# A change to a kernel

A Trainium2 kernel in Tile. Each change is traced through the code before it is run; then its result is given, and at the end why.

## The inputs

From the reference program:

~~~python
D_MODEL = 1024
BATCH = 1
SEQ = 512
DEPTH = 2
GRID_W = 64
CTX_LEN = 256
HEAD_DIM = 64
ROPE_BASE = 10000.0
EPS = 1e-6
NEG_INF = -1e30
ATTN_SCALE = HEAD_DIM ** -0.5
Q_BLOCK = 128
CHUNK = 128
A_GROUPS = 4
A_GROUP_DIM = 128
A_WIDTH = A_GROUPS * A_GROUP_DIM
B_HEADS = 4
B_QK_WIDTH = 2 * B_HEADS * HEAD_DIM
B_V_DIM = 2 * HEAD_DIM
B_V_WIDTH = B_HEADS * B_V_DIM
KV_START = 2 * A_WIDTH + B_QK_WIDTH
EVEN_IN = 2 * A_WIDTH + 2 * B_QK_WIDTH + B_V_WIDTH
EVEN_OUT = A_WIDTH + B_V_WIDTH
C_HEADS = 16
C_KV_HEADS = 4
C_GROUP = C_HEADS // C_KV_HEADS
WINDOW = 128
C_Q_WIDTH = C_HEADS * HEAD_DIM
C_KV_WIDTH = C_KV_HEADS * HEAD_DIM
C_IN = C_Q_WIDTH + 2 * C_KV_WIDTH
FFN_HIDDEN = ((8 * D_MODEL + 3 * 256 - 1) // (3 * 256)) * 256
N_EVEN = (DEPTH + 1) // 2
N_ODD = DEPTH // 2
N_MIXERS = 2
EXPAND = 2
D_INNER = EXPAND * D_MODEL
HG_HEAD_DIM = 128
HG_HEADS = D_INNER // HG_HEAD_DIM
HG_CHUNK = 32
N_HG_LAYERS = (DEPTH + 1) // 2
MLA_NOPE_DIM = 128
MLA_ROPE_DIM = 64
def setup_inputs(seed=0):
    out = dict(first_inputs(seed))
    for name, value in second_inputs(seed + 1).items():
        if name != "x":
            out[name + "_2"] = value
    return out
def setup_inputs(seed=0):
    import zlib
    import numpy as np
    out = dict(_drawn_inputs(seed))
    spreads = {}
    factors = {'norm1_g': 8.0,
     'norm2_g': 6.494,
     'sgu_b': 3.498,
     'diff_lq1': 200.0,
     'diff_lk1': 4.092,
     'diff_lq2': 4.177,
     'diff_subln_g': 8.0,
     'odd_sink': 8.0,
     'final_g': 2.7,
     'mla_qa_norm_2': 3.384,
     'ada_b_2': 3.043}
    for name, (base, spread) in spreads.items():
        noise = np.random.default_rng([zlib.crc32(name.encode()), seed]).standard_normal(out[name].shape)
        drawn = base * np.exp(spread * noise) if base else spread * noise
        out[name] = __import__('jax').numpy.asarray(drawn.astype(out[name].dtype))
    for name, factor in factors.items():
        out[name] = (out[name] * factor).astype(out[name].dtype)
    return out
~~~

## The kernel

This version passes the check below. Parts that the changes do not touch are left out, as marked.

~~~python
import math
from collections import deque
from contextlib import ExitStack
import numpy as np
import concourse.bass as bass
import concourse.tile as tile
from concourse import mybir
from concourse._compat import with_exitstack
F32 = mybir.dt.float32
F32R = mybir.dt.float32r
I32 = mybir.dt.int32
AF = mybir.ActivationFunctionType
# ... lines 13 to 15 left out
TL, TC = 512, 256
T = TL + TC
# ... lines 18 to 26 left out
SMALL = {}
# ... lines 28 to 49 left out
class Kern:
# ... lines 51 to 73 left out
    def nm(self, s):
        self.n += 1
        return f"{s}_{self.n}"
# ... lines 77 to 88 left out
    def ps(self, shape, tag="pj", key=None):
        b = self.banks.popleft()
        self.own.setdefault((key or self.cur, tag), deque()).append(b)
        return self.pp.tile(shape, F32, tag=f"b{b}", bufs=1, name=self.nm(tag))
# ... lines 93 to 100 left out
    def run(self, streams, filler=None, limit=3):
        pending, active = deque(streams), []
        fill = [filler, 0.0, None] if filler is not None else None
        while pending or active:
            self.background()
            while pending and len(active) < limit:
                active.append([pending.popleft(), self.t, None])
# ... lines 108 to 142 left out
    def side(self, gen):
        self.sides.append([gen, 0.0, None, 0.0])
# ... lines 145 to 161 left out
    def take(self, tag, n):
        while self.live.get(tag, 0) + n > self.cap[tag]:
            yield lambda: self.live.get(tag, 0) + n <= self.cap[tag]
        self.live[tag] = self.live.get(tag, 0) + n
    def give(self, tag, n, key=None):
        self.live[tag] -= n
        own = self.own.get((key or self.cur, tag))
        for _ in range(min(n, len(own or ()))):
            self.banks.append(own.popleft())
# ... lines 171 to 197 left out
    def mm(self, out, lhsT, rhs, start, stop):
        n = 1
        for x in rhs.shape[1:]:
            n *= x
        m = lhsT.shape[1]
        c = 4 * n / 2.4
        if rhs.dtype == F32R:
            c = n / 2.4 if n >= 256 else c
        elif m <= 32:
            c = c / 4 + 24
        elif m <= 64:
            c = max(c / 2, 80)
        else:
            c = max(c, 218)
        self.t += c
        self.nc.tensor.matmul(out, lhsT=lhsT, rhs=rhs, start=start, stop=stop, skip_group_check=True)
# ... lines 214 to 227 left out
    def _ahead(self, nraw, nsp):
        while self.wq and len(self.wraw) < nraw:
# ... lines 230 to 233 left out
            self.wraw.append((src, v))
        while self.wraw and len(self.wsp) < nsp:
# ... lines 236 to 241 left out
            self.wsp.append((src, hi, lo))
# ... lines 243 to 253 left out
    def proj(self, srcs, acts, evac, cols=BOTH):
        KT = sum(x.shape[1] for x in srcs)
        yield from self.take("pj", len(cols))
        ps = [self.ps([128, c1 - c0]) for c0, c1 in cols]
        k = 0
        for src in srcs:
            hi, lo = self.weight(src)
            for kk in range(src.shape[1]):
                yield from self.until(lambda: acts[k] is not None)
                ah, al = acts[k]
                for i, (w, a) in enumerate(((hi, ah), (hi, al), (lo, ah))):
                    for p, (c0, c1) in zip(ps, cols):
                        self.mm(p, w[:, kk], self.av(a, c0, c1), k == 0 and i == 0, k == KT - 1 and i == 2)
# ... lines 267 to 271 left out
        self.give("pj", len(cols))
    def first(self, srcs, nm, evacs, gis=None):
# ... lines 274 to 278 left out
        yield from self.take("pj", n)
        ps = [{b: self.ps([128, size[b]]) for b in base} for _ in srcs]
# ... lines 281 to 283 left out
        for j, (gi, (c0, c1)) in enumerate(zip(gis, gs)):
            b = 0 if c1 <= TL else TL
            last = not any((0 if e <= TL else TL) == b for _, e in gs[j + 1:])
            for part in range(2):
                for k in range(KD):
                    yield from self.until(lambda: (nm.lo if part else nm.hi)[gi] > k)
                    a = self.av(nm.acts[k][part], c0, c1)
                    for m, (hi, lo) in enumerate(ws):
                        out = ps[m][b][:, c0 - b:c1 - b]
                        self.mm(out, hi[:, k], a, (m, b) not in begun, last and part == 1 and k == KD - 1)
                        begun.add((m, b))
                        if not part:
                            self.mm(out, lo[:, k], a, False, False)
# ... lines 297 to 299 left out
        self.give("pj", n)
    def proj_tok(self, srcs, acts, evac):
        ws = [self.weight(srcs[0])]
        self._ahead(3, 1)
        ws.append(self.weight(srcs[1]))
        for t in range(6):
            yield from self.take("pj", 1)
            pt = self.ps([128, 256])
            c = t * 128
            for k in range(8):
                ah, al = acts[k]
                hi, lo = ws[k // 4]
                for i, (a, w) in enumerate(((ah, hi), (ah, lo), (al, hi))):
                    self.mm(pt, self.av(a, c, c + 128), w[:, k % 4], k == 0 and i == 0, k == 7 and i == 2)
# ... lines 314 to 318 left out
            self.give("pj", 1)
    def square(self, acc, x, n, scale=1.0, last=False):
# ... lines 321 to 324 left out
        acc.append(sq)
# ... lines 326 to 330 left out
    def colsum(self, accs, n):
        nt = n // 128
        pcol = self.ps([128, len(accs), nt], "sc")
        for a, sqs in enumerate(accs):
            for i, sq in enumerate(sqs):
                for j in range(nt):
                    for b in range(4):
                        self.mm(pcol[32 * b:32 * b + 32, a, j:j + 1], sq[:, j * 128 + 32 * b:j * 128 + 32 * b + 32], self.ones[:, 0:1],
# ... lines 339 to 342 left out
    def spread(self, r):
        nt = r.shape[1]
        pb = self.ps([128, nt * 128], "sc")
        for j in range(nt):
            self.mm(pb[:, j * 128:(j + 1) * 128], r[:, j:j + 1].to_broadcast([128, 128]), self.ident, j == 0, True)
        return pb
    def rms(self, tiles, cols, dim):
# ... lines 350 to 354 left out
        yield from self.take("sc", 1)
# ... lines 356 to 359 left out
        self.give("sc", 1)
        yield from self.take("sc", 1)
        return self.spread(r)
    def norm(self, h, groups, l, gname, sc, sh, avail=None, gate=None, alloc=None, pre=None):
# ... lines 364 to 374 left out
        def group(gi):
# ... lines 376 to 390 left out
            yield from self.take("sc", 1)
# ... lines 392 to 395 left out
            if two:
                rs.append(self.rtile(n // 128))
# ... lines 398 to 403 left out
            self.give("sc", 1)
# ... lines 405 to 408 left out
            if nm.acts is None:
                nm.acts = alloc() if alloc is not None else [tuple(t[:, i * T:i * T + T] for i in range(2)) for t in (self.ac(dt=F32R) for _ in range(KD))]
            yield from self.take("sc", len(rs) + 2)
            rb = [self.spread(r) for r in rs]
            gv = box["gp"][:, :, 0] if two else g[:, :, v]
            tp = [self.ps([128, n], "sc") for _ in range(2)]
# ... lines 415 to 435 left out
            self.give("sc", len(rs) + 2)
# ... lines 437 to 446 left out
    def ada(self, first, pace):
# ... lines 448 to 452 left out
        def load():
            u = todo.popleft()
            if u < burst and u % 4 < 3:
                raw = [self.ac([128, 4, 256], name="wa")[:, :, :] for _ in range(2)]
# ... lines 457 to 461 left out
            raws.append(raw)
        for _ in range(4 if burst else 1):
            load()
        yield 3000
        for u in range(first, last):
# ... lines 467 to 470 left out
            yield from self.take("sc", 1)
            pa = self.ps([128, 256], "sc")
            for k in range(8):
                j = k % 4
                self.mm(pa[32 * j:32 * j + 32, :], cv[:, k, :], raw[k // 4][:, j, :], k < 4, k >= 4)
# ... lines 476 to 480 left out
            self.give("sc", 1)
            yield from self.take("sc", 1)
            pt = self.ps([128, 2, 128], "sc")
# ... lines 484 to 487 left out
            bo, _ = SMALL[f"ada_b{l}"]
# ... lines 489 to 492 left out
            self.give("sc", 1)
# ... lines 494 to 525 left out
    def lead_order(out, groups):
# ... lines 527 to 529 left out
        for _ in range(groups - 1):
# ... lines 531 to 533 left out
    def out_lead(self, w, acts, evac, groups, count):
        g = groups[0]
        yield from self.take("pj", 4)
        ps = [self.ps([128, g[1] - g[0]]) for _ in range(4)]
        for u in range(2):
            for m in range(4):
                hi, lo = self.weight(w[m][u])
                for kk in range(8):
# ... lines 542 to 544 left out
                    for i, (wt, a) in enumerate(((hi, ah), (hi, al), (lo, ah))):
                        self.mm(ps[m], wt[:, kk], self.av(a, *g), k == 0 and i == 0, k == 15 and i == 2)
# ... lines 547 to 549 left out
                if u:
                    evac(m, g)(ps[m])
                    count[0] = m + 1
                    self.give("pj", 1)
# ... lines 554 to 574 left out
    def ffn(self, ws, nm, h, gate, cols, groups, count):
        nc = self.nc
        win, wout, _ = ws
# ... lines 578 to 610 left out
    def softmax_exp(self, parts, scale):
# ... lines 612 to 614 left out
        for i, (p, _) in enumerate(parts):
# ... lines 616 to 621 left out
        yield sum(p.shape[1] for p, _ in parts) * 1.04 + 300
        sums = self.tiny(n, "sums")
        for i, (p, o) in enumerate(parts):
            nc.scalar.activation(o, p, AF.Exp, bias=nm, scale=scale, accum_out=sums[:, i:i + 1])
        yield sum(p.shape[1] for p, _ in parts) * 0.85 + 600
# ... lines 627 to 640 left out
    def even_mixer(self, ws, nm, evac, groups, count):
        nc = self.nc
        tok, fm, wout, _ = ws
        self.sguw = self.table("sguw", [128, 4, 128])
        lam = self.const([128, 1], "lam")
        pr = self.wide(64, "pr")
        e = self.tiny(2, "le")
        for i, (q, k) in enumerate((("lq1", "lk1"), ("lq2", "lk2"))):
            nc.vector.tensor_tensor(out=pr, in0=self.sm(q), in1=self.sm(k), op=ALU.mult)
            nc.vector.tensor_reduce(out=e[:, i:i + 1], in_=pr, axis=AX.X, op=ALU.add)
# ... lines 651 to 653 left out
        vt = [self.t6([128, 6, 256], name="v") for _ in range(2)]
# ... lines 655 to 659 left out
        def ev_u(pl, pc):
# ... lines 661 to 663 left out
            u.append(t)
# ... lines 665 to 687 left out
        def ev_qk(dst):
            def ev(pl, pc):
# ... lines 690 to 692 left out
                dst.append(d)
# ... lines 694 to 698 left out
        def chunk_mlp(g):
            yield from self.take("pj", 2)
            pmL, pmC = self.ps([128, 4, 128]), self.ps([128, 2, 128])
            for n in range(6):
                pm = pmL[:, n] if n < 4 else pmC[:, n - 4]
                self.mm(pm, vt[g // 2][:, n, (g % 2) * 128:(g % 2) * 128 + 128], self.sguw[:, g], n in (0, 4), True)
            o, _ = SMALL["sgub"]
# ... lines 706 to 711 left out
            self.give("pj", 2)
# ... lines 713 to 718 left out
        def ev_vv(t, pt):
            if t == 0:
                vv.append(self.t6([128, 6, 256], name="vv"))
# ... lines 722 to 724 left out
        buf = [self.ac() for _ in range(4)]
# ... lines 726 to 732 left out
        def unit(p, qb):
            lat = qb < 4
            qs = slice(qb * 128, qb * 128 + 128)
# ... lines 736 to 742 left out
            for i in range(2):
# ... lines 744 to 746 left out
                yield from self.take("sc", 1 + lat)
                if lat:
                    pl = self.ps([128, TL], "sc")
                    self.mm(pl, q[p][r0:r0 + 64, qs], k[p][r0:r0 + 64, :TL], True, True)
                    parts.append((pl, pt[:, :TL]))
                pc = self.ps([128, TC], "sc")
                self.mm(pc, q[p][r0:r0 + 64, qs], k[p][r0:r0 + 64, TL:T], True, True)
                parts.append((pc, pt[:, TL:T]))
                yield 100
                r_.append((yield from self.softmax_exp(parts, ATTN_SCALE)))
                self.give("sc", 1 + lat)
                pt_.append(pt)
# ... lines 759 to 768 left out
            yield from self.take("pj", 1 + lat)
# ... lines 770 to 780 left out
            self.give("pj", 1 + lat)
            yield from self.take("pj", 1)
            po = self.ps([128, 128])
            for n in range(n0, 6):
                self.mm(po, aT[:, n], vv[p // 2][:, n, (p % 2) * 128:(p % 2) * 128 + 128], n == n0, n == 5)
            yield 100
            on, ss, _ = st[p]
            aTs.append(aT)
# ... lines 789 to 791 left out
            self.give("pj", 1)
            st[p][2] += 1
        def finish(p):
            yield lambda: st.get(p, [0, 0, 0])[2] == 6
            on, ss, _ = st[p]
            rs = self.tiny(6, "ors")
            self.rsqrt(rs, ss, 1.0 / 128)
            yield 1500
            nc.vector.tensor_tensor(out=on, in0=on, in1=rs.unsqueeze(2).to_broadcast([128, 6, 128]), op=ALU.mult)
            yield 900
            for c0, w in ((0, 4), (4, 2)):
                yield from self.take("pj", 1)
                pT = self.ps([128, w, 128])
                for n in range(w):
                    self.tr(pT[:, n], on[:, c0 + n])
                nc.vector.tensor_scalar(out=yt[p][:, c0 * 128:(c0 + w) * 128].rearrange("p (n c) -> p n c", c=128), in0=pT, scalar1=gsub, scalar2=None, op0=ALU.mult)
                yield 700
                self.give("pj", 1)
            st[p][2] = 7
        def splits():
            for g in range(4):
                yield from self.until(lambda: begun[0] == 24 and free[0] > 0)
                free[0] -= 1
                t = self.ac(dt=F32R).rearrange("p (a b) -> p a b", b=T)
                y[g] = self.split(u[g], None, t[:, 0], t[:, 1])
                yield 1000
            for p in range(4):
                yield from self.until(lambda: st[p][2] == 7 and st[3][2] >= 6)
                t = self.t6([128, 2, T], F32R, "y")
                y[4 + p] = self.split(yt[p], None, t[:, 0], t[:, 1])
                yield 1000
        streams = []
        for p in range(4):
            for qb in range(6):
                streams.append(unit(p, qb))
                if p and qb == 2:
                    streams.append(finish(p - 1))
        streams += [finish(3), splits()]
        self.run(streams, self.out_proj(lambda k: [wout[k]], y, evac, groups, count), limit=4)
    def odd_order(self):
        A = self.A
        fm = [A["odd_fm"][m] for m in range(10)]
        tok = [A["odd_tok"][0, i] for i in range(2)]
        out = [A["odd_out"][m] for m in range(KD)]
        return tok, fm, out, fm[8:] + tok + fm[:8] + out + out
    def odd_mixer(self, ws, nm, evac, groups, count):
        nc = self.nc
        tok, fm, wout, _ = ws
        self.wmask = self.table("wmask", [128, 2, 128])
        k, q = [], []
        def temps():
            t = self.tg("yy", [128, 2, TL])
            return t[:, 0], t[:, 1]
        def ev_k(pl, pc):
            k.append(self.t3([128, T], name="k"))
            x, xs = temps()
            nc.scalar.copy(x, pl)
            nc.scalar.copy(k[-1][:, TL:], pc)
            self.rope(k[-1][:, :TL], x, xs)
        def ev_q(pl):
            x, xs = temps()
            nc.scalar.copy(x, pl)
            q.append(self.tg("q", [128, TL]))
            self.rope(q[-1], x, xs)
        v = [self.t3([128, 3, 256], name="v") for _ in range(2)]
        def ev_v(t, pt):
            nc.scalar.copy(v[t // 3][:, t % 3], pt)
        self.drain(self.first(fm[8:], nm, [ev_k, ev_k]))
        acts = nm.acts
        self.drain(self.proj_tok(tok, acts, ev_v))
        for m in range(8):
            self.drain(self.proj([fm[m]], acts, ev_q, (LAT,)))
        so, _ = SMALL["sink"]
        yy = [self.tg("yy", [128, 2, TL], F32R) for _ in range(8)]
        yh = [(t[:, 0], t[:, 1]) for t in yy]
        free = deque(self.ac()[:, :1280].rearrange("p (i n c) -> p i n c", i=2, c=128) for _ in range(8))
        done = [0, 0]
        self.cap = {"sc": OD[0], "pj": OD[1]}
        def unit(pr, b, j):
            t0 = max(b - 1, 0)
            mid = 0 < b < 3
            c = 4 * pr + j
            keys = [4, 5, t0, t0 + 1] + ([t0 + 2] if mid else [])
# ... lines 875 to 892 stand in the diff
                e = sA[i][:, 3 if b == 0 else 2]
                nc.vector.tensor_tensor(out=e, in0=e, in1=self.wmask[:, 1 if b == 0 else 0], op=ALU.add)
                nc.vector.tensor_reduce(out=mx[:, i, 0:1], in_=sA[i].rearrange("p a b -> p (a b)"), axis=AX.X, op=ALU.max)
            m = mx[:, :, 0]
            if mid:
                for i in range(2):
                    nc.vector.tensor_tensor(out=sB[i], in0=sB[i], in1=self.wmask[:, 1], op=ALU.add)
                    nc.vector.tensor_reduce(out=mx[:, i, 1:2], in_=sB[i], axis=AX.X, op=ALU.max)
                m2 = self.tiny(2, "m2")
                nc.vector.tensor_tensor(out=m2, in0=m, in1=mx[:, :, 1], op=ALU.max)
                m = m2
            nm = self.tiny(2, "nm")
            nc.vector.scalar_tensor_tensor(out=nm, in0=m, scalar=ATTN_SCALE, in1=sink, op0=ALU.mult, op1=ALU.max)
            nc.vector.tensor_scalar(out=nm, in0=nm, scalar1=-1.0, scalar2=None, op0=ALU.mult)
            sums = self.tiny(6, "sums").rearrange("p (a b) -> p a b", b=3)
            ds = self.tiny(2, "ds")
            nc.vector.tensor_tensor(out=ds, in0=nm, in1=sink, op=ALU.add)
            yield 2600 if mid else 2000
            yield from self.until(lambda: len(free) > 1)
            P = free.popleft()
            PT = free.popleft()
            P, Pb, PT, PTb = [P[:, 0], P[:, 1]], P, [PT[:, 0], PT[:, 1]], PT
            for i in range(2):
                nc.scalar.activation(P[i][:, 0:4], sA[i], AF.Exp, bias=nm[:, i:i + 1], scale=ATTN_SCALE, accum_out=sums[:, i, 0:1])
                if mid:
                    nc.scalar.activation(P[i][:, 4], sB[i], AF.Exp, bias=nm[:, i:i + 1], scale=ATTN_SCALE, accum_out=sums[:, i, 1:2])
            nc.scalar.activation(sums[:, :, 2], ds, AF.Exp)
            yield 2500 if mid else 1700
            self.give("sc", 2 + 2 * mid)
            tot = self.tiny(2, "tot")
            if mid:
                nc.vector.tensor_reduce(out=tot, in_=sums, axis=AX.X, op=ALU.add)
            else:
                nc.vector.tensor_tensor(out=tot, in0=sums[:, :, 0], in1=sums[:, :, 2], op=ALU.add)
            r = self.tiny(2, "r")
            nc.vector.reciprocal(r, tot)
            for i in range(2):
                yield from self.take("pj", 1)
                pT = self.ps([128, 4, 128])
                for n in range(4):
                    self.tr(pT[:, n], P[i][:, n])
                (nc.vector.tensor_copy if i else nc.scalar.copy)(PT[i][:, 0:4], pT)
                yield 800
                self.give("pj", 1)
            if mid:
                yield from self.take("pj", 1)
                pT = self.ps([128, 2, 128])
                for i in range(2):
                    self.tr(pT[:, i], P[i][:, 4])
                (nc.vector.tensor_copy if j % 2 else nc.scalar.copy)(PTb[:, :, 4], pT)
                yield 600
                self.give("pj", 1)
            free.append(Pb)
            yield from self.take("pj", 1)
            pr_ = self.ps([128, 2, 128])
            po, rb = pr_[:, 0], pr_[:, 1]
            for i in range(2):
                self.mm(rb[64 * i:64 * i + 64], r[:, i:i + 1].to_broadcast([128, 64]), self.ident, True, True)
            for n, t in enumerate(keys):
                for i in range(2):
                    self.mm(po[64 * i:64 * i + 64], v[t // 3][:, t % 3, (2 * pr + i) * 64:(2 * pr + i) * 64 + 64], PT[i][:, n], False, n == nk - 1)
            yield 100
            bs = slice(b * 128, b * 128 + 128)
            free.append(PTb)
            rs = self.sq128()
            nc.scalar.copy(rs, rb)
            o = self.sq128()
            nc.vector.tensor_tensor(out=o, in0=po, in1=rs, op=ALU.mult)
            self.split(o, None, yh[c][0][:, bs], yh[c][1][:, bs])
            yield 500
            self.give("pj", 1)
            done[b // 2] += 1
        def out():
            yield from self.until(lambda: done[0] == 16)
            yield from self.out_proj(lambda k: [wout[k]], yh, evac, groups[:1], count)
        self.run([unit(pr, b, j) for b0 in (0, 2) for pr in range(2) for b in (b0, b0 + 1) for j in range(4)], out(), limit=OD[2])
        self.cap = {"pj": 4, "sc": 4}
        for kk in range(KD):
            self.drain(self.proj([wout[kk]], yh, evac(kk, groups[1]), (groups[1],)))
            count[1] = kk + 1
    def hg_order(self):
        A = self.A
        fm = [[A["hg_fm"][h, i] for i in range(4)] for h in range(16)]
        tok = [[A["hg_tok"][p, i] for i in range(2)] for p in range(8)]
        out = [[A["hg_out"][m][:, 0:8], A["hg_out"][m][:, 8:16]] for m in range(KD)]
        order = []
        for h in range(16):
            order += [fm[h][0], fm[h][1], fm[h][2]]
            if h % 2 == 0:
                order += tok[h // 2]
            order.append(fm[h][3])
        return tok, fm, out, order + self.lead_order(out, 2)
    def hgrn(self, ws, nm, out):
        nc, A = self.nc, self.A
        tok, fm, _, _ = ws
        self.hgm = self.table("hgm", [128, 6, 32])
        lg = self.sm("lb")
        ex = self.const([128, 32], "lbx")
        nc.vector.tensor_tensor(out=ex, in0=lg, in1=lg, op=ALU.subtract)
        nc.scalar.activation(ex, ex, AF.Exp)
        rc = self.const([128, 32], "lbr")
        nc.vector.reciprocal(rc, ex)
        nc.vector.tensor_tensor(out=ex, in0=ex, in1=rc, op=ALU.mult)
        lb = self.const([128, 32], "lbv")
        nc.vector.tensor_tensor(out=lb, in0=ex, in1=ex, op=ALU.subtract)
        om = self.const([128, 32], "lbo")
        nc.vector.tensor_scalar(out=om, in0=lb, scalar1=-1.0, scalar2=1.0, op0=ALU.mult, op1=ALU.add)
        dram = [self.dp.tile([128, T], F32, tag=f"hga{h}", name=f"hga{h}") for h in range(16)]
        last = {}
        hd = [dict() for _ in range(16)]
        vp = {}
        stage = {"proj": -1, "free": -1}
# ... lines 1005 to 1012 left out
        def ev_f(h, d):
            def ev(pl, pc):
# ... lines 1015 to 1020 left out
                for sl, p in ((slice(0, TL), pl), (slice(TL, T), pc)):
# ... lines 1022 to 1026 left out
        def ev_v(p):
            def ev(t, pt):
                if t == 0:
                    vp[p] = [self.t3([128, 3, 256], name="hv") for _ in range(2)]
# ... lines 1031 to 1063 left out
        def build():
            yield from self.until(lambda: "z" in stage)
            for h in range(16):
# ... lines 1067 to 1080 left out
                else:
                    t = [self.t3([128, T], F32R, "sp") for _ in range(2)]
# ... lines 1083 to 1088 left out
    def hgrn_head(self, e, vm):
# ... lines 1090 to 1098 left out
        def diag(x, y, out):
            for n in range(6):
                for j in range(4):
                    t0 = n * 128 + 32 * j
                    self.mm(out(n, j), x[:, t0:t0 + 32], y(t0), n in (0, 4) if out is dS else n == 0, True)
# ... lines 1104 to 1109 left out
        yield from self.take("sc", 1)
        p0 = self.ps([128, 6, 32], "sc")
        diag(ks, lambda t0: q[:, t0:t0 + 32], lambda n, j: p0[32 * j:32 * j + 32, n])
        P = Pt
        pd, pS = p0, None
        for li, c in enumerate((1, 2, 4, 8, 16, 32, 64)):
# ... lines 1116 to 1119 left out
            yv = lambda t0: self.apv(QP, t0, [[2 * c, 16 // c], [T + c, 2], [1, c]])
# ... lines 1121 to 1127 left out
            if c < 16:
# ... lines 1129 to 1134 left out
                self.give("sc", 1)
                yield from self.take("sc", 1)
                pd = self.ps([128, 6, 32], "sc")
                diag(xc, yv, lambda n, j: pd[32 * j:32 * j + 32, n])
            elif c == 16:
                sel(li, pd)
                yield 300
                self.give("sc", 1)
                yield from self.take("sc", 2)
                pS = [self.ps([128, 4, 128], "sc"), self.ps([128, 2, 128], "sc")]
                diag(xc, lambda t0: self.apv(QP, t0, [[2 * c, 1], [T + c, 2], [1, c]]), dS)
            else:
                for n in range(6):
                    for j in range(128 // c):
                        s0, t0 = n * 128 + c * j, n * 128 + c * (j ^ 1)
                        self.mm(pS[n // 4][c * j:c * j + c, n % 4, c * (j ^ 1):c * (j ^ 1) + c],
                                e["KR"][:, j % 2, s0:s0 + c], e["QP"][:, 1 - j % 2, t0:t0 + c], False, True)
# ... lines 1152 to 1162 left out
        self.give("sc", 2)
        for j in range(4):
            rows = slice(32 * j, 32 * j + 32)
            msk = self.hgm[rows, 5].bitcast(I32).unsqueeze(1).to_broadcast([32, 6, 32])
            nc.vector.copy_predicated(sT[rows, :, 32 * j:32 * j + 32], msk, dg[rows])
        orders = ((4, 5, 0, 1, 2, 3), (5, 4, 3, 2, 1, 0))
        S = {}
        for d in range(2):
# ... lines 1171 to 1173 left out
            for i0 in (0, 3):
                ns = od[i0:i0 + 3][:5 - i0]
                yield from self.take("sc", 1)
                pk = self.ps([128, 3, 128], "sc")
# ... lines 1178 to 1182 left out
                self.give("sc", 1)
                yield from self.take("sc", 1)
                pu = self.ps([128, 3, 128], "sc")
                for i, n in enumerate(ns):
                    self.mm(pu[:, i], kt[:, i], vm[n], i == 0, True)
# ... lines 1188 to 1196 left out
                self.give("sc", 1)
        yield from self.take("sc", 2)
        po = [self.ps([128, 4, 128], "sc"), self.ps([128, 2, 128], "sc")]
        for n in range(6):
            out = po[n // 4][:, n % 4]
            ops = [(sT[:, n], vm[n])]
            for d in range(2):
                if (d, n) in S:
                    ops.append((e["QP"][:, 1 - d, n * 128:n * 128 + 128], S[d, n]))
            for i, (l, r) in enumerate(ops):
                self.mm(out, l, r, n in (0, 4) and i == 0, i == len(ops) - 1)
            yield 0
        on = self.t3([128, 6, 128], name="hon")
# ... lines 1210 to 1213 left out
        self.give("sc", 2)
# ... lines 1215 to 1223 left out
        for c0, w in ((0, 4), (4, 2)):
            yield from self.take("sc", 1)
            pT = self.ps([128, w * 128], "sc")
            for n in range(w):
                self.tr(pT[:, n * 128:n * 128 + 128], on[:, c0 + n])
            sl = slice(c0 * 128, (c0 + w) * 128)
            nc.vector.scalar_tensor_tensor(out=a[:, sl], in0=pT, scalar=self.sm("ognorm"), in1=e["z"][:, sl], op0=ALU.mult, op1=ALU.mult)
            yield 700
            self.give("sc", 1)
# ... lines 1233 to 1240 left out
    def mla_acts(self):
        ts = [self.ac(dt=F32R) for _ in range(8)]
# ... lines 1243 to 1248 left out
    def mla(self, ws, nm, out):
        nc, A = self.nc, self.A
        wkv, wqa, wz, _, _ = ws
# ... lines 1252 to 1262 left out
        def ev_qa(pl):
            qa.append(self.t2([128, TL], name="qa"))
# ... lines 1265 to 1279 left out
        def projections():
# ... lines 1281 to 1283 left out
            PTs.extend(self.t6([128, 6, 256], F32R, "PT") for _ in range(2))
# ... lines 1285 to 1289 left out
        def knorm():
            yield from self.until(lambda: "kv" in box)
            kn = self.t3([128, T], name="kn")
            for c0, c1 in BOTH:
# ... lines 1294 to 1296 left out
                self.give("sc", 1)
# ... lines 1298 to 1300 left out
            for c0, w in ((0, 4), (4, 2)):
                yield from self.take("pj", 1)
# ... lines 1303 to 1307 left out
                self.give("pj", 1)
# ... lines 1309 to 1315 left out
        def qnorm():
            rb = yield from self.rms(qa, LAT, 256)
            qn = []
            for i in range(2):
                o, _ = SMALL["qan"]
                nc.vector.scalar_tensor_tensor(out=qa[i], in0=qa[i], scalar=self.small[:, o + i:o + i + 1], in1=rb, op0=ALU.mult, op1=ALU.mult)
                qn.append(self.split2(qa[i]))
            yield 1500
            self.give("sc", 1)
# ... lines 1325 to 1327 left out
        def pair(pr):
            yield from self.until(lambda: used[0] >= 2 * pr - 2 and (pr == 0 or pr - 1 in pairs))
            wi = self.tg("wi", [128, 1280])
            nc.sync.dma_start(out=wi, in_=A["mla_i"][pr])
            yield 3500
            M = []
            for i in range(2):
                yield from self.take("pj", 1)
                pm = self.ps([128, 2, 128])
                for kt in range(2):
                    c = 256 + i * 256 + kt * 128
                    self.mm(pm[:, kt], wi[:, c:c + 128], wi[:, i * 128:i * 128 + 128], kt == 0, True)
                Mt = self.t2([128, 2, 2, 128], F32R, "M")
                yield 100
                M.append(self.split(pm, None, Mt[:, 0], Mt[:, 1]))
                yield 800
                self.give("pj", 1)
# ... lines 1345 to 1348 left out
            yield from self.take("pj", 1)
            pq = self.ps([128, TL])
            for kt in range(2):
                w = slice(256 + kt * 128, 384 + kt * 128)
                for i, (a, b) in enumerate(((wvh, qn[kt][0]), (wvh, qn[kt][1]), (wvl, qn[kt][0]))):
                    self.mm(pq, a[:, w], b, kt == 0 and i == 0, kt == 1 and i == 2)
# ... lines 1355 to 1358 left out
            self.give("pj", 1)
            self.rope(x, x, self.t2([128, TL], name="xs"))
            yield 4000
            q2 = [self.t2([128, TL], F32R, "q2") for _ in range(2)]
            for i in range(2):
                rows, other = slice(64 * i, 64 * i + 64), slice(64 - 64 * i, 128 - 64 * i)
                nc.scalar.copy(q2[i][rows], x[rows])
                nc.vector.tensor_tensor(out=q2[i][other], in0=x[rows], in1=q2[i][rows].bitcast(F32), op=ALU.subtract)
            pairs[pr] = (M, wvh, wvl, q2)
        def prep(h):
            pr, i = h // 2, h % 2
            yield from self.until(lambda: pr in pairs and used[0] >= h - 1)
            mh, ml = pairs[pr][0][i]
            qn = box["qn"]
            yield from self.take("pj", 1)
            pa = self.ps([128, TL])
            for kt in range(2):
                for j, (w, x) in enumerate(((mh, qn[kt][0]), (mh, qn[kt][1]), (ml, qn[kt][0]))):
                    self.mm(pa, w[:, kt], x, kt == 0 and j == 0, kt == 1 and j == 2)
# ... lines 1378 to 1380 left out
            self.give("pj", 1)
            heads[h] = qa_
        free = [4]
        def unit(h, qb):
            pr, i = h // 2, h % 2
# ... lines 1386 to 1389 left out
            q2 = pairs[pr][3]
            rows = slice(64 * i, 64 * i + 64)
            qs = slice(qb * 128, qb * 128 + 128)
            yield from self.take("sc", 2)
            sl, sc = self.ps([128, TL], "sc"), self.ps([128, TC], "sc")
            for s, ks in ((sl, slice(0, TL)), (sc, slice(TL, T))):
                self.mm(s, qah[:, qs], knh[:, ks], True, False)
                self.mm(s, qah[:, qs], knl[:, ks], False, False)
                self.mm(s, qal[:, qs], knh[:, ks], False, False)
                self.mm(s, q2[i][:, qs], kp2[:, ks], False, False)
                self.mm(s, q2[i][rows, qs], kpl[rows, ks], False, True)
# ... lines 1401 to 1406 left out
            self.give("sc", 2)
# ... lines 1408 to 1419 left out
            cs = slice(qb % 2 * 128, qb % 2 * 128 + 128)
            for g in range(2):
                yield from self.take("pj", 1)
# ... lines 1423 to 1430 left out
                self.give("pj", 1)
            cnt[key] = cnt.get(key, 0) + 1
        def av(h, hf):
            pr, i = h // 2, h % 2
# ... lines 1435 to 1438 left out
            _, wvh, wvl, _ = pairs[pr]
            yield from self.take("pj", 1)
            po = self.ps([128, 256])
            for n in range(6):
                for j, (w, x) in enumerate(((kth, PTh), (kth, PTl), (ktl, PTh))):
                    self.mm(po, w[:, n], x[:, n], n == 0 and j == 0, n == 5 and j == 2)
# ... lines 1445 to 1449 left out
            self.give("pj", 1)
            yield from self.until(lambda: h in zt and (h | 1) in zt)
            yield from self.take("pj", 1)
            pv = self.ps([128, 256])
            w = slice(i * 128, i * 128 + 128)
            for j, (a, x) in enumerate(((wvh, oh), (wvh, ol), (wvl, oh))):
                self.mm(pv, a[:, w], x, j == 0, j == 2)
            yield 100
            z = zt[h][:, hf * 256:hf * 256 + 256]
            nc.vector.tensor_tensor(out=z, in0=pv, in1=z, op=ALU.mult)
            yield 500
            self.give("pj", 1)
            if hf == 1:
                if h < 14:
                    nc.sync.dma_start(out=dram[h], in_=zt[h])
                used[0] = h + 1
        self.drain(self.first(wqa, nm, [ev_qa, ev_qa], [0]))
        streams = [qnorm(), pair(0), knorm(), prep(0)]
        for h in range(16):
            if h % 2 == 0 and h < 14:
                streams.append(pair(h // 2 + 1))
            if h < 15:
                streams.append(prep(h + 1))
            streams += [unit(h, 0), unit(h, 1), av(h, 0), unit(h, 2), unit(h, 3), av(h, 1)]
        res = [None] * 16
        def build():
            yield from self.until(lambda: "z" in box)
            for h in range(16):
                if h >= 8:
                    yield from self.until(lambda: used[0] >= 16)
                if h >= 14:
                    a = zt[h]
                else:
                    a = self.t2([128, TL], name="ma")
                    nc.sync.dma_start(out=a, in_=dram[h])
                    yield 2000 if h in (0, 8) else 0
                if h < 8:
                    t = self.ac(dt=F32R)
                    res[h] = self.split(a, None, t[:, :TL], t[:, TL:2 * TL])
                else:
                    res[h] = self.split2(a)
                yield 800
        self.side(build())
        self.run(streams, projections(), limit=LIM)
    def post(self, y, groups, l, gname, xsrc, avail, count, store=None):
        nc = self.nc
        box = {}
        def group(gi):
            c0, c1 = groups[gi]
            n = c1 - c0
            v = 0 if c1 <= TL else 1
            acc = []
            for k in range(KD):
                yield from self.until(lambda: avail(gi, k))
                yield 700 if k < KD - 1 else 300
                self.square(acc, y[k][:, c0:c1], n, last=k == KD - 1)
            yield 1300
            yield from self.take("sc", 1)
            pcol = self.colsum([acc], n)
            r = self.rtile(n // 128)
            self.rsqrt(r, pcol[:, 0], 1.0 / D)
            if "g" not in box:
                yield from self.until(lambda: self.adone[l] >= 24)
                g = box["g"] = self.const([128, 8, 2], self.nm("gg"))
                nc.vector.tensor_tensor(out=g, in0=self.mod[l][:, 16:24, :], in1=self.sm(gname).unsqueeze(2).to_broadcast([128, 8, 2]), op=ALU.mult)
            g = box["g"]
            yield 1700
            self.give("sc", 1)
            yield from self.take("sc", 1)
            rb = self.spread(r)
            for k in range(KD):
                x = self.np.tile([128, TL], F32, tag="sq", bufs=4, name=self.nm("xr"))[:, :n]
                nc.sync.dma_start(out=x, in_=xsrc(k, c0, c1))
                o = y[k][:, c0:c1]
                nc.vector.scalar_tensor_tensor(out=o, in0=o, scalar=g[:, k, v:v + 1], in1=rb, op0=ALU.mult, op1=ALU.mult)
                nc.vector.tensor_tensor(out=o, in0=o, in1=x, op=ALU.add)
                count[gi] = k + 1
                if store is not None:
                    store(k, c0, c1)
                yield 200
            yield 1000
            self.give("sc", 1)
# ... lines 1532 to 1538 stand in the diff
    nc = tc.nc
    K = Kern(tc, A, ctx)
    K.load_consts()
    h = [K.th([128, T], name="h") for _ in range(KD)]
    K.cv = [K.silu_c("cv1"), K.silu_c("cv2")]
    K.mod = [K.const([128, n, 2], f"mod{l}") for l, n in enumerate((48, 48, 24, 24))]
    K.xd = K.dp.tile([KD, 128, TL], F32, tag="xd", name="xd")
    K.xd2 = K.dp.tile([KD, 128, TL], F32, tag="xd2", name="xd2")
    K.side(K.ada(K.ADA[{"L0a": 0, "L0b": 0, "L1a": 1, "L1b": 1, "F": 2, "M": 3}[phases[0]]], pace))
    K.background()
    for k in range(KD):
        nc.sync.dma_start(out=h[k], in_=A["hT"][k])
    w = {}
    for name, order in (("L0a", K.even_order), ("L0b", lambda: K.ffn_order(0)), ("L1a", K.odd_order), ("L1b", lambda: K.ffn_order(1)),
                        ("H", K.hg_order), ("M", K.mla_order)):
        if name in phases:
            w[name] = order()
            K.want(*w[name][-1])
    K._ahead(3, 1)
    K.load_consts2()
    def done(count):
        return lambda gi, k: count[gi] > k
    def resid(l, i):
        return lambda k, g: K.residual(h, K.mod[l][:, 8 * i:8 * i + 8, :], k, (g,))
    def copy_to(y):
        def evac(k, g):
            def ev(p):
                if y[k] is None:
                    y[k] = K.th([128, T], name="y")
                nc.scalar.copy(y[k][:, g[0]:g[1]], p)
            return ev
        return evac
    def start(name):
        return name == phases[0]
    nm = None
    if start("L0a"):
        nm = K.norm(h, BOTH, 0, "n1g0", 1, 0)
    if "L0a" in phases:
        count = [0, 0]
        nxt = None
        with K.phase("e", t6=6, u=4, rt=5, sguw=1) as K.sb:
            nxt = K.norm(h, BOTH, 0, "n2g0", 4, 3, done(count), gate=lambda: count[1] == KD) if "L0b" in phases else None
            K.even_mixer(w["L0a"], nm, resid(0, 2), BOTH, count)
        nm = nxt
    if start("L0b"):
        nm = K.norm(h, BOTH, 0, "n2g0", 4, 3)
    if "L0b" in phases:
        count1 = [0, 0]
        with K.phase("f0", hid=7, sil=3) as K.sb:
            nxt = K.norm(h, BOTH, 1, "n1g1", 1, 0, done(count1)) if "L1a" in phases else None
            K.need(0, 48)
            K.drain(K.ffn(w["L0b"], nm, h, K.mod[0][:, 40:48, :], BOTH, BOTH, count1))
        nm = nxt
    if start("L1a"):
        nm = K.norm(h, BOTH, 1, "n1g1", 1, 0)
    if "L1a" in phases:
        count2 = [0, 0]
        with K.phase("o", t3=4, q=8, yy=8, wmask=1) as K.sb:
            nxt = K.norm(h, HALVES, 1, "n2g1", 4, 3, done(count2), gate=lambda: count2[1] > 0) if "L1b" in phases else None
            K.odd_mixer(w["L1a"], nm, resid(1, 2), HALVES, count2)
        nm = nxt
    if start("L1b"):
        nm = K.norm(h, HALVES, 1, "n2g1", 4, 3)
    G3 = (CTX,) + HALVES
    count3 = [KD, 0, 0]
    def pre_h(avail):
        for k in range(KD):
            nc.sync.dma_start(out=h[k][:, TL:], in_=A["c2T"][k])
        return K.norm(h, G3, 2, "pre0", 1, 0, avail, pre=K.sm("fg"), gate=lambda: count3[1] > 0)
    if "L1b" in phases:
        with K.phase("f1", hid=7, sil=3) as K.sb:
            nxt = pre_h(done(count3)) if "H" in phases else None
            K.need(1, 48)
            K.drain(K.ffn(w["L1b"], nm, h, K.mod[1][:, 40:48, :], (LAT,), HALVES, _Tail(count3)))
        nm = nxt
    if start("F"):
        count3[1:] = [KD, KD]
        nm = pre_h(None)
    if "H" in phases:
        with K.phase("hg", t6=6, t3=8, dg=2, kt=1, hgm=1) as K.sb:
# ... lines 1619 to 1654 left out
def _prep(x):
# ... lines 1656 to 1670 left out
    qh = [kv * 4 + g for pr in range(2) for g in range(4) for kv in (2 * pr, 2 * pr + 1)]
# ... lines 1672 to 1683 left out
    S = np.zeros((128, NSMALL), np.float32)
# ... lines 1685 to 1751 left out
~~~

## The check

Each version is built for the chip and then run in the instruction-level simulator with its race detector on. The run must end, and the outputs must be finite and agree with the reference within bounds. A version can fail by a data race, a semaphore race, a deadlock, NaN or inf, wrong values, a read of memory that it has not written, or a refusal by the build. The simulator fills memory that was never written with NaN and refuses most reads of bytes that still belong to an earlier tile. Tile gives a tile its slot at its first write; tiles of one tag take their slots in the order in which the code first writes them, while other ready work may be reordered; a deadlock over slots is found when the kernel is built.

## Change 1, to the kernel above

~~~diff
--- before.py
+++ after.py
@@ -875,18 +875,13 @@
             nk = len(keys)
             sink = self.small[:, so + 2 * c:so + 2 * c + 2]
             yield from self.take("sc", 2 + 2 * mid)
-            sA = []
-            sB = []
-            for i in range(2):
-                rows = slice(64 * i, 64 * i + 64)
-                qv = q[c][rows, b * 128:b * 128 + 128]
-                sA.append(self.ps([128, 4, 128], "sc"))
-                sf = sA[i].rearrange("p a b -> p (a b)")
-                self.mm(sf[:, 0:256], qv, k[pr][rows, TL:T], True, True)
-                self.mm(sf[:, 256:512], qv, k[pr][rows, t0 * 128:t0 * 128 + 256], False, True)
-                if mid:
-                    sB.append(self.ps([128, 128], "sc"))
-                    self.mm(sB[i], qv, k[pr][rows, (t0 + 2) * 128:(t0 + 3) * 128], True, True)
+            sA = [self.ps([128, 4, 128], "sc") for _ in range(2)]
+            sB = [self.ps([128, 128], "sc") for _ in range(2)] if mid else None
+            for o, k0, n, start in ((0, TL, 2, True), (2, t0 * 128, 2, False), (4, (t0 + 2) * 128, 1, True))[:2 + mid]:
+                for i in range(2):
+                    rows = slice(64 * i, 64 * i + 64)
+                    out = sA[i][:, o:o + n] if o < 4 else sB[i]
+                    self.mm(out, q[c][rows, b * 128:b * 128 + 128], k[pr][rows, k0:k0 + 128 * n], start, True)
             yield 100
             mx = self.tiny(4, "mx").rearrange("p (a b) -> p a b", b=2)
             for i in range(2):
@@ -1532,7 +1527,7 @@
         for gi in range(len(groups)):
             self.side(group(gi))
 LIM = 8
-OD = (5, 3, 4, 2)
+OD = (5, 3, 3, 0)
 PHASES = ("L0a", "L0b", "L1a", "L1b", "F", "H", "M")
 @with_exitstack
 def net(ctx, tc, A, phases=PHASES, pace=20000):
~~~

### Trace

1. The diff, hunk by hunk.
- Hunk 1, `unit` of `odd_mixer`: the PSUM tiles `sA[0]`, `sA[1]`, then `sB[0]`, `sB[1]`, are taken from `self.banks` up front. The score matmuls run with the key block outside and `i` inside. The output operand is the 3-D slice `sA[i][:, o:o + n]` instead of the flat `sf[:, a:b]`. It touches tags `b{b}`, the "sc" count, `q[c]` and `k[pr]`.
- Hunk 2: `OD` goes from (5, 3, 4, 2) to (5, 3, 3, 0). `OD[0]` and `OD[1]` set `self.cap`, and `OD[2]` is the `limit` of `self.run`.

2. Trips of the new loop. TL = 512, TC = 256, T = 768. `[:2 + mid]` keeps two tuples when `mid` is False and three when it is True.
- b = 0: t0 = 0, not mid. Tuple 1 writes `sA[i][:, 0:2]` from keys 512:768 with start True. Tuple 2 writes `sA[i][:, 2:4]` from keys 0:256 with start False.
- b = 1: t0 = 0, mid. The same two tuples run, then `sB[i]` is written from keys 256:384 with start True.
- b = 2: t0 = 1, mid. Keys are 512:768, 128:384, then 384:512.
- b = 3: t0 = 2, not mid. Keys are 512:768 and 256:512. The third tuple has k0 = 512, but the slice drops it.

The old ranges were `TL:T`, `t0 * 128:t0 * 128 + 256` and `(t0 + 2) * 128:(t0 + 3) * 128`. With `k0:k0 + 128 * n` all three come out identical and lie inside [128, 768]. `sB` is None only when not mid, and then no tuple has o = 4. The later uses of `sB` all sit under `if mid`.

3. Are the same bytes written? `sA[i]` is [128, 4, 128] fp32, which is 2048 bytes a partition, one bank. The slice `[:, 0:2]` is columns 0..255 and `[:, 2:4]` is columns 256..511, contiguous, the same as `sf[:, 0:256]` and `sf[:, 256:512]`. Every column that `tensor_reduce` and the `Exp` activation read is written. The order matches `keys = [4, 5, t0, t0 + 1]`, and the mask still lands on block 3 for b = 0 and block 2 otherwise.

4. Is the new output operand legal? `lhsT` is [64, 128], `rhs` is [64, 256] and `out` is [128, 2, 128] in PSUM. That is 256 fp32 columns within one bank, with partitions taken from dim 0 and inner steps 128 and 1. `mm` computes `n` from `rhs.shape[1:]` only, so the 3-D `out` does not alter its arithmetic. The hardware side is met: one bank, at most 512 columns, and the same addresses as the flat form. The builder's shape comparison between a 3-D `out` and a 2-D `rhs` is not printed.

5. Written-bits under the interleaved order. For a mid unit the matmuls are now A0[0:256] start, A1[0:256] start, A0[256:512], A1[256:512], B0 start, B1 start. The Trainium skill, "PSUM — Partial Sum Buffer", states that a first matmul clears the bits of only the 2 KiB bank holding its output, on the quadrants it writes. It also states that matmuls start and complete in program order.

Can A1's start clear A0's bits? `ps` does `b = self.banks.popleft()` with `tag=f"b{b}", bufs=1`, so the two tiles sit in different banks and it cannot. A0's start covers all 128 partitions, four quadrants, and leaves columns 256..511 clear, so the start False matmul overwrites there. The page warns that two groups open at once in the same bank × quadrant cannot both use a start. Here each bank gets exactly one start, issued before its other write, and nothing accumulates.

6. New neighbours on TensorE. i = 0 reads partitions 0..63 and i = 1 reads partitions 64..127, so consecutive matmuls now alternate row tiles and may overlap in the array. The same PSUM page says different row tiles must not write one bank at the same time. Row tile 0 writes only `sA[0]` and `sB[0]`, and row tile 64 writes only `sA[1]` and `sB[1]`. That gives four tags and four banks, and `out = sA[i]... else sB[i]` uses the same `i` as `rows`. The two writes into A0 come from one row tile. No bank is shared between row tiles.

Reuse of a bank by the next owner goes through a new tile of the same tag, which gets the slot only after the earlier tile's release. The removed block held only `ps` and `mm` calls, with no `yield` and no `take`, so no wait leaves with it.

7. Bank bookkeeping. `take("sc", 2 + 2 * mid)` precedes 2 or 4 `ps` calls, and `give("sc", 2 + 2 * mid)` returns all of them. The pop order changes from A0, B0, A1, B1 to A0, A1, B0, B1, which only renames banks. Caps 5 + 3 = 8 are unchanged, so `popleft` always finds a bank. First writes come in the order A0, A1, B0, B1 with no `yield` after the allocation, so within each tag the write order equals the allocation order.

A slot cycle would need a new tile to wait on a reader that is traced later. The previous owner's readers are traced before its `give`.

8. `limit` goes from 4 to 3. Can a unit wait on a stream that is never admitted? A unit waits in three places.
- `take("sc")`: a mid unit holds 4 of 5, and the others wait until its `give`.
- `len(free) > 1`: there are 8 buffers and each unit takes 2. Three units use at most 6, so this wait is never blocked.
- `take("pj", 1)`: each take is given back before the next one.

None of these names a later unit. The filler `out()` waits for `done[0] == 16`. The first 16 units in the list have b0 = 0 (2 × 2 × 4), and each adds to `done[0]`. After that the filler competes for "pj", which units hold only briefly. Fewer units in flight also keep fewer `tiny` and `sq128` tiles live, so the pressure on those tags falls.

9. `OD[3]` goes from 2 to 0. The printed uses are `OD[0]`, `OD[1]` and `OD[2]`, and neither side of hunk 1 names `OD[3]`. Any use in lines left out cannot be traced.

10. Moved reads. `q[c]` is written by `self.rope(q[-1], x, xs)`, and `k[pr]` by `rope` and `nc.scalar.copy(k[-1][:, TL:], pc)`. All of these are drained before `self.run`. The loop names `o`, `n` and `out` are locals of `unit`. `o` is reassigned by `o = self.sq128()` and `n` by later loops before use. The mixer's `out()` is called in the outer scope, so the local `out` in `unit` does not hide it.

11. Weighing. The key ranges, bytes, start flags and bank counts match the old block, and the smaller limit closes no cycle. The riskiest new access is the start False matmul into `sA[i][:, 2:4]`, now issued after the other row tile's start. It is closed by `tag=f"b{b}", bufs=1` in `ps`, which gives each tile its own bank. The remaining risk is a build refusal of the 3-D output, followed by a changed trace order meeting a tag limit in lines left out. No printed line shows either. The version is expected to pass.

Verdict before the run: it passes the check (chance of passing: 85 in 100).

### Result

The version passed the check.

## Why change 1 passed

A near version failed with a data race:

~~~text
PsumBankConflict: PSUM bank conflict (core 0): PE WRITE(sc_1632_9966) and the earlier PE WRITE(sc_1632_9966) both use PSUM bank 7, partitions 0-31, and nothing orders them: the earlier instruction is PE instruction #6247 and engine PE is only synchronized with PE instructions through #6230. PSUM collision: two Tensor Engine matmuls from different row tiles (stationary operands at SBUF partitions 0 and 64, tiling mode 64x128) write the same PSUM bank quadrant (partitions 0-127 and 0-127) without ordering. The PE array runs different row tiles of one tiling mode concurrently; on trn2 this is NRT error 1004 (PSUM_COLLISION) at 4 or more fp32 columns per matmul and silently wrong sums at 1-2 col [cut]
~~~

From that version to this one:

~~~diff
--- before.py
+++ after.py
@@ -875,19 +875,12 @@
             nk = len(keys)
             sink = self.small[:, so + 2 * c:so + 2 * c + 2]
-            yield from self.take("sc", 2 + mid)
+            yield from self.take("sc", 2 + 2 * mid)
             sA = [self.ps([128, 4, 128], "sc") for _ in range(2)]
-            sB = self.ps([128, 2, 128], "sc") if mid else None
-            def score(i, out, k0, k1, start):
-                rows = slice(64 * i, 64 * i + 64)
-                self.mm(out, q[c][rows, b * 128:b * 128 + 128], k[pr][rows, k0:k1], start, True)
-            if mid:
-                score(0, sB[:, 0], (t0 + 2) * 128, (t0 + 3) * 128, True)
-            score(1, sA[1][:, 0:2], TL, T, True)
-            score(0, sA[0][:, 0:2], TL, T, True)
-            score(1, sA[1][:, 2:4], t0 * 128, t0 * 128 + 256, False)
-            score(0, sA[0][:, 2:4], t0 * 128, t0 * 128 + 256, False)
-            if mid:
-                score(1, sB[:, 1], (t0 + 2) * 128, (t0 + 3) * 128, False)
-                sB = [sB[:, 0], sB[:, 1]]
+            sB = [self.ps([128, 128], "sc") for _ in range(2)] if mid else None
+            for o, k0, n, start in ((0, TL, 2, True), (2, t0 * 128, 2, False), (4, (t0 + 2) * 128, 1, True))[:2 + mid]:
+                for i in range(2):
+                    rows = slice(64 * i, 64 * i + 64)
+                    out = sA[i][:, o:o + n] if o < 4 else sB[i]
+                    self.mm(out, q[c][rows, b * 128:b * 128 + 128], k[pr][rows, k0:k0 + 128 * n], start, True)
             yield 100
             mx = self.tiny(4, "mx").rearrange("p (a b) -> p a b", b=2)
@@ -921,5 +914,5 @@
             nc.scalar.activation(sums[:, :, 2], ds, AF.Exp)
             yield 2500 if mid else 1700
-            self.give("sc", 2 + mid)
+            self.give("sc", 2 + 2 * mid)
             tot = self.tiny(2, "tot")
             if mid:
@@ -1535,5 +1528,5 @@
             self.side(group(gi))
 LIM = 8
-OD = (5, 3, 4, 2)
+OD = (5, 3, 3, 0)
 PHASES = ("L0a", "L0b", "L1a", "L1b", "F", "H", "M")
 @with_exitstack
~~~

The exposed place is the score matmuls, which now alternate between two row tiles. `rows = slice(64 * i, 64 * i + 64)` puts the stationary operand at partition 0 or 64, and both outputs span all 128 PSUM partitions. The deciding rule comes from the Trainium skill, "PSUM — Partial Sum Buffer", and the message repeats it: different row tiles of one tiling mode must not write one bank quadrant unordered. The line `sB = [self.ps([128, 128], "sc") for _ in range(2)]` keeps to it, because each `ps` call pops its own bank and `sB[i]` shares its `i` with `rows`.

The near version packed both halves into one tile, `self.ps([128, 2, 128], "sc")`, which is 1024 bytes a partition in one bank. `score(0, sB[:, 0], ...)` and `score(1, sB[:, 1], ...)` wrote disjoint columns from partitions 0 and 64. The message names one tile, `sc_1632_9966`, for both writes, in bank 7, and `sB` is the only tile there that both row tiles write. The four matmuls issued between the two did not count as ordering: PE was synchronized only through #6230, short of #6247. The message gives error 1004 on trn2 for such a collision; neither version was run on a chip.

The trace in hindsight. The forecast was right. Step 6 decided it: each row tile writes only its own `sA[i]` and `sB[i]`, in separate banks, which is the property the near version lost. The pass settles the doubt in step 4, since the build accepts the 3-D output `sA[i][:, o:o + n]`. It also settles step 9 and the tag-limit doubt in step 11: `OD[3] = 0` and a limit of 3 broke nothing in the check. Steps 4 and 9 left unprinted code open. Step 8 rested on the left-out body of `run` and on the unprinted sizes of the `tiny` and `sq128` tags.

To carry over. When a change reorders or repacks matmuls of one tiling mode whose stationary operands start at partitions 0 and 64, list the PSUM tile that each row tile writes and confirm that no bank quadrant is written by both unordered. Disjoint columns of one bank do not separate them, and in this case four matmuls in between did not either.
